# A change to a kernel

A Trainium2 kernel in raw Bass. Each change is traced through the code before it is run; then its result is given, and at the end why.

## The inputs

From the reference program:

~~~python
D_MODEL = 2048
BATCH = 1
SEQ = 256
DEPTH = 1
DEC_BATCH = 1
DEC_SEQ = 64
PAST_LEN = 128
CHUNK = 64
N_PAST_CHUNKS = 8
A_REACH = N_PAST_CHUNKS * CHUNK
HEAD_DIM = 128
H_A = 8
H_B = 8
W_A = H_A * HEAD_DIM
W_B = H_B * HEAD_DIM
REL_CLIP = 128
N_REL = 2 * REL_CLIP + 1
D_FF = 4 * D_MODEL
D_PLE = 256
Q_BLOCK = 128
RMS_EPS = 1e-6
D_IN = 3 * W_A + 3 * W_B + H_B + 2 * D_MODEL
SPLITS = [int(s) for s in np.cumsum([W_A, W_A, W_A, W_B, W_B, W_B, H_B, D_MODEL])]
SCALE = HEAD_DIM ** -0.5
NEG = -1e30
kernel_name = 'hybrid_chunkband_fox_stream_step'
_drawn_inputs = setup_inputs
def setup_inputs(seed: int = 0) -> dict:
    key = jax.random.key(seed)
    ks = jax.random.split(key, 32)
    f32 = jnp.float32
    la = min(A_REACH, PAST_LEN)
    def nrm(k, shape, scale=1.0):
        return jax.random.normal(k, shape, f32) * scale
    def gain(k, shape):
        return 1.0 + 0.05 * jax.random.normal(k, shape, f32)
    return {
        'x_prompt': nrm(ks[0], (BATCH, SEQ, D_MODEL)),
        'x_sample': nrm(ks[1], (DEC_BATCH, DEC_SEQ, D_MODEL)),
        'p_prompt': nrm(ks[2], (DEPTH, BATCH, SEQ, D_PLE)),
        'p_sample': nrm(ks[3], (DEPTH, DEC_BATCH, DEC_SEQ, D_PLE)),
        'cache_a_k': nrm(ks[4], (DEPTH, DEC_BATCH, la, H_A, HEAD_DIM)),
        'cache_a_v': nrm(ks[5], (DEPTH, DEC_BATCH, la, H_A, HEAD_DIM)),
        'cache_b_k': nrm(ks[6], (DEPTH, DEC_BATCH, PAST_LEN, H_B, HEAD_DIM)),
        'cache_b_v': nrm(ks[7], (DEPTH, DEC_BATCH, PAST_LEN, H_B, HEAD_DIM)),
        'cache_b_logf': jax.nn.log_sigmoid(3.0 + nrm(ks[8], (DEPTH, DEC_BATCH, PAST_LEN, H_B))),
        'g_mix': gain(ks[9], (DEPTH, D_MODEL)),
        'w_in': nrm(ks[10], (DEPTH, D_MODEL, D_IN), D_MODEL ** -0.5),
        'b_f': 3.0 + 0.5 * jax.random.normal(ks[11], (DEPTH, H_B), f32),
        'rel_bias': nrm(ks[12], (DEPTH, H_A, N_REL), 0.1),
        'w_a_proj': nrm(ks[13], (DEPTH, W_A, D_MODEL), W_A ** -0.5),
        'w_b_proj': nrm(ks[14], (DEPTH, W_B, D_MODEL), W_B ** -0.5),
        'w_o': nrm(ks[15], (DEPTH, D_MODEL, D_MODEL), D_MODEL ** -0.5),
        'g_mlp': gain(ks[16], (DEPTH, D_MODEL)),
        'w_up': nrm(ks[17], (DEPTH, D_MODEL, D_FF), D_MODEL ** -0.5),
        'w_down': nrm(ks[18], (DEPTH, D_FF, D_MODEL), D_FF ** -0.5),
        'g_ple': gain(ks[19], (DEPTH, D_MODEL)),
        'w_ple_gate': nrm(ks[20], (DEPTH, D_MODEL, D_MODEL), D_MODEL ** -0.5),
        'w_ple_proj': nrm(ks[21], (DEPTH, D_PLE, D_MODEL), D_PLE ** -0.5),
        'g_final': gain(ks[22], (D_MODEL,)),
    }
def setup_inputs(seed=0):
    import zlib
    import numpy as np
    out = dict(_drawn_inputs(seed))
    spreads = {}
    factors = {'cache_b_logf': 20.643, 'rel_bias': 7.67, 'g_ple': 22.38}
    for name, (base, spread) in spreads.items():
        noise = np.random.default_rng([zlib.crc32(name.encode()), seed]).standard_normal(out[name].shape)
        drawn = base * np.exp(spread * noise) if base else spread * noise
        out[name] = __import__('jax').numpy.asarray(drawn.astype(out[name].dtype))
    for name, factor in factors.items():
        out[name] = (out[name] * factor).astype(out[name].dtype)
    return out
~~~

## The kernel

This version passes the check below. Parts that the changes do not touch are left out, as marked.

~~~python
import numpy as np
import concourse.bass as bass
from concourse import mybir
F32 = mybir.dt.float32
F32R = mybir.dt.float32r
ALU = mybir.AluOpType
ACT = mybir.ActivationFunctionType
AX_X = mybir.AxisListType.X
P = 128
D_MODEL = 2048
HEADS = 8
HD = 128
PAST = 128
NEW = 64
SEQ = 256
TOK = NEW + SEQ
KEYS = PAST + TOK
KB = D_MODEL // P
D_FF = 4 * D_MODEL
QUARTERS = D_FF // D_MODEL
D_PLE = 256
CHUNK = 64
SLAB_KB = 8
SLAB = SLAB_KB * P
SLOTS = 4
EPS = 1e-6
SCALE = HD ** -0.5
NEG = -1e30
REL_CLIP = 128
BIAS_ROW = 384
S0, S1 = 0, PAST + NEW
P0, P1, P2 = S1, S1 + P, S1 + P + SEQ
UNITS = 2 * HEADS
T_UNIT = 0
T_MERGE = T_UNIT + 3 * UNITS
T_OUT = T_MERGE + 3 * KB
T_FF = T_OUT + KB
T_PLE = T_FF + QUARTERS * 2 * KB
T_GATE = T_PLE + 2
T_END = T_GATE + KB
MIX, MLP, PLE, FINAL = range(4)
HEAD = 3
HEAD_SLABS = [2 * t for t in range(HEAD)] + [2 * t + 1 for t in range(HEAD)]
HEAD_BANKS = (2, 3, 0)
X_CHUNKS = ((0, 2), (2, 2), (4, 4), (8, 4), (12, 4))
WF_GROUPS = 4
WF_STEP = P // WF_GROUPS
LAST_TOK = TOK - 2 * P
Y_BLOCKS = 4
HALF_KB = KB // 2
Y_PIECES = ((0, 0), (0, 1), (1, 0), (1, 1), (2, 0), (2, 1), (0, 2), (0, 3), (1, 2), (1, 3))
Y_COLS = (0, D_MODEL, 2 * D_MODEL)
Y_BANKS = (0, 1, 6, 7, 4 + (T_GATE + KB - 1) % 2)
SUM_BANKS = (2, 3, 4 + T_GATE % 2)
class Panel:
    def __init__(self, first, stride=0, turn=0):
        self.first, self.stride, self.turn = first, stride, turn
        self.half = first % 2
    def plus(self, n):
        return Panel(self.first + n, self.stride, self.turn)
    def count(self, per=1, add=0):
        fixed = per * self.first + add
        return fixed + self.turn * (per * self.stride) if self.stride else fixed
    def loads(self):
        fixed = 16 * (self.first // 2 + 1)
        return fixed + self.turn * (8 * self.stride) if self.stride else fixed
class Unit:
    def __init__(self, head, mixer):
        self.head, self.mixer = head, mixer
    def count(self, per=1, add=0):
        return self.head * (2 * per) + (per * self.mixer + add)
def hybrid_layer(nc, io):
    from contextlib import ExitStack
    with ExitStack() as ctx:
        def sb(name, shape, dt=F32):
            return ctx.enter_context(nc.sbuf_tensor(name, shape, dt))
        def sem(name):
            return ctx.enter_context(nc.semaphore(name))
        def under(name, shape, dt=F32):
            guard = nc.sbuf_tensor(name, shape, dt)
            t = guard.__enter__()
            guard.__exit__(None, None, None)
            return t
        w_raw = sb("w_raw", [P, SLOTS, SLAB])
        w_hi = sb("w_hi", [P, SLOTS, SLAB], F32R)
        w_lo = sb("w_lo", [P, SLOTS, SLAB], F32R)
# ... lines 87 to 90 left out
        o_lo = sb("o_lo", [P, KB * TOK], F32R)
        y_rows = under("y_rows", [P, 2 * D_MODEL + D_MODEL // 2])
        m_hi = sb("m_hi", [P, KB * TOK], F32R)
        wf_raw = sb("wf_raw", [P, KB * HEADS])
        wf = sb("wf", [P, KB * HEADS])
        m_lo = sb("m_lo", [P, KB * TOK], F32R)
        gains = sb("gains", [P, 4 * KB])
        b_f = sb("b_f", [HEADS, 1])
        ident = sb("ident", [P, P])
        ones = sb("ones", [P, P])
        rstd = sb("rstd", [P, TOK])
        mean = sb("mean", [P, TOK])
        ssq = sb("ssq", [P, TOK])
        sq = sb("sq", [P, TOK])
        eps = sb("eps", [P, 1])
        neg_max = sb("neg_max", [P, 3])
        unused = sb("unused", [P, 1])
        exp_sum = sb("exp_sum", [P, 3])
        inv_sum = sb("inv_sum", [P, 3])
        f_query = sb("f_query", [P, 3])
        tmp = sb("tmp", [P, 6 * TOK])
        h = under("h", [P, KB * TOK])
        q_t = [sb(f"q_t{m}", [P, TOK]) for m in range(2)]
        k_t = [sb(f"k_t{m}", [P, KEYS]) for m in range(2)]
        v_t = [sb(f"v_t{m}", [P, NEW + TOK]) for m in range(2)]
        v_cache = [sb(f"v_cache{m}", [P, HD]) for m in range(2)]
        v_rows = sb("v_rows", [P, 3 * HD])
        bias = [sb(f"bias{m}", [P, P2]) for m in range(2)]
        f_keys = sb("f_keys", [P, KEYS])
        probs = sb("probs", [P, P2])
        probs_t = sb("probs_t", [P, 512])
        logf = sb("logf", [HEADS, KEYS])
        f_sum = f_keys
        banks = ctx.enter_context(nc.psum_tensor("banks", [P, 8, 512], F32))
        SCORES, SAMPLE, VALUES, TURNED = 4, 5, 6, 7
        SUMS = VALUES
        GATE_BANK = 4
        FORGET = SAMPLE
        o_acc = banks[:, VALUES, 0:TOK]
        bias_rows = nc.dram_tensor("bias_rows", [HEADS, P, 2 * P], F32).ap()
        f_rows = nc.dram_tensor("f_rows", [HEADS, KEYS], F32).ap()
        def blk(t, n, count=1):
            return t[:, bass.ds(n * TOK, count * TOK)]
        def tm(n, count=1):
            return tmp[:, n * TOK:(n + count) * TOK]
        def squares(c):
            return ple_part[:, c * 4 * TOK:(c + 1) * 4 * TOK]
        def gain(which, n):
            return gains[:, bass.ds(n + which * KB, 1)]
        def f32(ap):
            return ap.bitcast(F32)
        s_slab = [sem(f"slab_loaded{i}") for i in range(SLOTS)]
        s_whi = sem("slab_hi_ready")
        s_wlo = sem("slab_lo_ready")
        s_mul = sem("slab_multiplied")
        s_acc = sem("acc_read")
        s_x = [sem(f"x_chunk_loaded{i}") for i in range(len(X_CHUNKS))]
        s_first = sem("first_quarter_loaded")
        s_first_hi = sem("first_quarter_hi_ready")
        s_first_lo = sem("first_quarter_lo_ready")
        s_wf = sem("forget_weights_loaded")
        s_wf_g = sem("forget_weights_gained")
        s_fmul = sem("forget_parts_multiplied")
        s_fcopy = sem("forget_parts_copied")
        s_fadd = sem("forget_parts_added")
        s_facc = sem("forget_logits_read")
        s_small = sem("gains_loaded")
        s_forget = sem("forget_inputs_loaded")
        s_h = sem("h_loaded")
        s_const = sem("constants_ready")
        s_zero = sem("pads_zeroed")
        s_eps = sem("eps_ready")
        s_xhi = sem("x_hi_ready")
        s_xlo = sem("x_split")
# ... lines 165 to 215 left out
        def acc_count(t, add=1):
            return t.count(1, add - (2 if t.first >= T_GATE else 0))
        def token_half(t, half):
            return t[:, half * (TOK // 2):(half + 1) * (TOK // 2)]
        def tokens_of(t, rows, block=0):
            last = block * TOK + min(rows * P + P, TOK)
            return t[:, last - P:last]
        def y_piece(n, at_bank):
            rows, group = Y_PIECES[n]
            first = Y_COLS[rows] + group * Y_BLOCKS * P
            if at_bank:
                return banks[:, Y_BANKS[n % len(Y_BANKS)], 0:Y_BLOCKS * P]
            return y_rows[:, first:first + Y_BLOCKS * P]
        def by_engine(n, e):
            return (n + 1 - e) // 2
        def after(eng, s, value):
            if not isinstance(value, int) or value > 0:
                eng.wait_ge(s, value)
        def stand(eng, s, value):
            eng.wait_ge(s, value)
            eng.sem_inc(s_pass, 1)
        block = ctx.enter_context(nc.Block())
        @block.sync
        def _(sp):
            def load_x(c):
                first, blocks = X_CHUNKS[c]
                cols = slice(first * TOK, (first + blocks) * TOK)
                sp.dma_start(h[:, cols], io["x_t"][:, cols]).then_inc(s_x[c], 16)
            def load_slab(s, slot):
                sp.dma_start(w_raw[:, slot, :], s).then_inc(s_slab[slot], 16)
            w = io["w_slabs"]
            sp.dma_start(gains[:, :], io["gains"]).then_inc(s_small, 16)
            for c in range(3):
                load_x(c)
            load_slab(w[1], 1)
            load_slab(w[2], 2)
            for c in range(3, len(X_CHUNKS)):
                load_x(c)
            load_slab(w[3], 3)
            slabs = 2 * T_END
            first = SLOTS + (slabs - SLOTS) % SLOTS
            for s in range(SLOTS, first):
                sp.wait_ge(s_wlo, s - SLOTS + 1)
                load_slab(w[s], s % SLOTS)
            with sp.Fori(0, (slabs - first) // SLOTS) as i:
                for j in range(SLOTS):
                    s = first + j
                    split = sp.snap(i * SLOTS + (s - SLOTS + 1))
                    sp.wait_ge(s_wlo, split)
                    load_slab(w[bass.ds(i * SLOTS + s, 1)].rearrange("a p n -> (a p) n"), s % SLOTS)
            for pair in range(len(Y_PIECES) // 2):
                rows, group = Y_PIECES[2 * pair]
                cols = slice(group * Y_BLOCKS * P, (group + 2) * Y_BLOCKS * P)
                src = y_rows[:, Y_COLS[rows] + cols.start:Y_COLS[rows] + cols.stop]
                sp.wait_ge(s_scaled[0], pair + 1)
                sp.wait_ge(s_scaled[1], pair + 1)
                dst = io["y"][rows * P:rows * P + P, cols] if rows < 2 else io["y_last"]
                sp.dma_start(dst, src).then_inc(s_stored, 16)
            sp.wait_ge(s_stored, 16 * (len(Y_PIECES) // 2))
        @block.tensor
        def _(pe):
            def multiply(t, hi, lo, ready=None, value=None, bank_read=False, second=None, between=None, base=0):
                pe_bank = base + t.half
                if bank_read:
                    pe.wait_ge(s_acc, t.first - 1)
                for half in range(2):
                    if half and between:
                        between()
                    pe.wait_ge(s_wlo, t.count(2, half + 1))
                    slot = 2 * t.half + half
                    for kk in range(SLAB_KB):
                        k = half * SLAB_KB + kk
                        if k == KB - 1 and ready:
                            pe.wait_ge(ready, value)
                        bank = pe_bank if second is None or half == 0 else second
                        out = banks[:, bank, 0:TOK]
                        ws = slice(kk * P, (kk + 1) * P)
                        xs = slice(k * TOK, (k + 1) * TOK)
                        lo_k, hi_k = (0, KB - 1) if second is None else (half * SLAB_KB, half * SLAB_KB + SLAB_KB - 1)
                        nc.tensor.matmul(out, w_hi[:, slot, ws], hi[:, xs], start=k == lo_k, stop=False)
                        nc.tensor.matmul(out, w_hi[:, slot, ws], lo[:, xs], start=False, stop=False)
                        mm = nc.tensor.matmul(out, w_lo[:, slot, ws], hi[:, xs], start=False, stop=k == hi_k)
                    mm.then_inc(s_mul, 1)
            def token_sums(n, value):
                pe.wait_ge(s_ssq, value)
                nc.tensor.matmul(banks[:, SUMS, 0:TOK], ones[:, :], ssq[:, :], start=True, stop=True).then_inc(s_sum, 1)
            def scores(u):
                m = u.mixer
                q, k, v = q_t[m], k_t[m], v_t[m]
                pe.wait_ge(s_acc, u.count(3, T_UNIT + 3))
                pe.wait_ge(s_ld[m], u.head * 80 + 80)
                after(pe, s_logit, u.count(2))
                nc.tensor.matmul(banks[:, SCORES, 0:P], q[:, NEW:NEW + P], k[:, S1:S1 + P], start=True, stop=True)
                nc.tensor.matmul(banks[:, SCORES, P:P + SEQ], q[:, NEW + P:TOK], k[:, S1:KEYS], start=True, stop=True)
                nc.tensor.matmul(banks[:, SAMPLE, S0:S1], q[:, 0:P], k[:, 0:S1], start=True, stop=True).then_inc(s_score, 1)
            def turn(u, whole):
                pe.wait_ge(s_prob, u.count(3, 2 if whole else 1))
                after(pe, s_tcopy, u.count())
                b = banks[:, TURNED, 0:3 * P]
                tr = nc.tensor.transpose(b[:, 0:P], probs[:, P0:P1], ident[:, :])
                if whole:
                    nc.tensor.transpose(b[:, P:2 * P], probs[:, P1:P1 + P], ident[:, :])
                    tr = nc.tensor.transpose(b[:, 2 * P:3 * P], probs[:, P1 + P:P2], ident[:, :])
                tr.then_inc(s_turn, 1)
            def attend(u):
                pe.wait_ge(s_tcopy, u.count(1, 1))
                pe.wait_ge(s_sturned, u.count(1, 1))
                pe.wait_ge(s_vrows, u.count(1, 1))
                after(pe, s_olo, u.count())
                vc = v_cache[u.mixer]
                new, first, second = (v_rows[:, j * HD:(j + 1) * HD] for j in range(3))
                nc.tensor.matmul(o_acc[:, 0:NEW], vc[:, :], probs_t[:, 0:NEW], start=True, stop=False)
                nc.tensor.matmul(o_acc[:, 0:NEW], new, probs_t[:, NEW:P], start=False, stop=True)
                nc.tensor.matmul(o_acc[:, NEW:NEW + P], first, probs_t[:, P:2 * P], start=True, stop=True)
                nc.tensor.matmul(o_acc[:, NEW + P:TOK], first, probs_t[:, 2 * P:3 * P], start=True, stop=False)
                nc.tensor.matmul(o_acc[:, NEW + P:TOK], second, probs_t[:, 3 * P:4 * P], start=False, stop=True).then_inc(s_pv, 1)
            def mix_in(t, between=None, bank_read=False):
                multiply(t, x_hi, x_lo, between=between, bank_read=bank_read)
            def unit(t, earlier, before, whole=False):
                mix_in(t)
                if earlier:
                    attend(earlier)
                scores(before)
                mix_in(t.plus(1))
                mix_in(t.plus(2), between=lambda: turn(before, whole))
            def merge(t, first=False):
                multiply(t, o_hi, o_lo, s_olo if first else None, UNITS, second=2 + t.half)
            def head_step(t, k, slot):
                out = banks[:, HEAD_BANKS[t], 0:TOK]
                ws, xs = slice(k % SLAB_KB * P, (k % SLAB_KB + 1) * P), slice(k * TOK, (k + 1) * TOK)
                nc.tensor.matmul(out, w_hi[:, slot, ws], x_hi[:, xs], start=k == 0, stop=False)
                nc.tensor.matmul(out, w_hi[:, slot, ws], x_lo[:, xs], start=False, stop=False)
                return nc.tensor.matmul(out, w_lo[:, slot, ws], x_hi[:, xs], start=False, stop=k == KB - 1)
            def forget_parts():
                for first in range(0, KB, WF_GROUPS):
                    for g in range(WF_GROUPS):
                        k = first + g
                        out = banks[g * WF_STEP:g * WF_STEP + HEADS, FORGET, 0:TOK]
                        mm = nc.tensor.matmul(out, wf[:, k * HEADS:(k + 1) * HEADS], blk(h, k), start=first == 0, stop=first + WF_GROUPS == KB)
                mm.then_inc(s_fmul, 1)
            pe.wait_ge(s_idle, 1)
            for cols in (512,) * 13 + (256,) * 4:
                nc.tensor.matmul(banks[:, TURNED, 0:cols], blk(m_lo, 8, 2)[:, 0:P], blk(m_lo, 8, 2)[:, 0:cols], start=True, stop=True)
            for half in range(2):
                for t in range(HEAD):
                    s = half * HEAD + t
                    for k in range(half * SLAB_KB, (half + 1) * SLAB_KB):
                        if t == 0:
                            pe.wait_ge(s_xlo, k + 1)
                        if s == 0 and k == 0:
                            pe.wait_ge(s_first_lo, 1)
                        elif k % SLAB_KB == (SLAB_KB // 2 if s == 0 else 0):
                            pe.wait_ge(s_wlo, s + 1)
                        mm = head_step(t, k, s % SLOTS)
                    mm.then_inc(s_mul, 1)
                    if s == HEAD:
                        pe.wait_ge(s_wf_g, 1)
                        forget_parts()
            pe.wait_ge(s_const, 3)
            token_sums(0, 1)
            mix_in(Panel(T_UNIT + 3))
            pe.wait_ge(s_facc, 1)
            scores(Unit(0, 0))
            mix_in(Panel(T_UNIT + 4))
            mix_in(Panel(T_UNIT + 5))
            turn(Unit(0, 0), True)
# ... lines 382 to 390 left out
            def last_scores():
                attend(Unit(HEADS - 1, 0))
                scores(last)
# ... lines 394 to 406 left out
            with pe.Fori(0, KB // 2) as i:
                for j in range(2):
                    multiply(Panel(T_OUT + j, 2, i), m_hi, m_lo, None if j else s_mlo, KB)
            def up(t, first=False):
                multiply(t, x_hi, x_lo, s_xlo if first else None, 2 * KB)
            def down(t, quarter):
                multiply(t, o_hi, o_lo, None if t.half == (T_FF + 1) % 2 else s_olo, quarter * KB + 2 * KB)
# ... lines 414 to 445 left out
            def gate(t, between=None):
                multiply(t, x_hi, x_lo, between=between, base=GATE_BANK)
# ... lines 448 to 472 left out
            def keep_busy(count):
                for n in range(count):
                    nc.tensor.transpose(banks[:, Y_BANKS[-1], 0:P], ident[:, :], ident[:, :])
# ... lines 476 to 495 left out
        def _(act):
            def split_weights(t, halves=(0, 1)):
                for half in halves:
                    slot = 2 * t.half + half
                    act.wait_ge(s_slab[slot], t.loads())
                    after(act, s_mul, t.count(2, half - SLOTS + 1))
                    nc.scalar.activation(w_hi[:, slot, :], w_raw[:, slot, :], ACT.Copy).then_inc(s_whi, 1)
            def split_slab(s):
                act.wait_ge(s_slab[s % SLOTS], 16 * (s // SLOTS + 1))
                after(act, s_mul, s - SLOTS + 1)
                nc.scalar.activation(w_hi[:, s % SLOTS, :], w_raw[:, s % SLOTS, :], ACT.Copy).then_inc(s_whi, 1)
            def root(n):
                act.wait_ge(s_sum, n)
                nc.scalar.activation(mean[:, :], banks[:, SUMS, 0:TOK], ACT.Sqrt, bias=eps[:, :], scale=1.0 / D_MODEL).then_inc(s_root, 1)
            def ready_root():
                nc.scalar.activation(unused[:, :], ones[:, 0:1], ACT.Sqrt)
            def load_unit(u):
# ... lines 513 to 516 left out
                def head(t):
                    return t[bass.ds(i, 1)].rearrange("a p n -> (a p) n")
# ... lines 519 to 523 left out
                else:
                    after(act, s_bias[1], i * 3)
                    act.dma_start(f_keys[:, :], f_rows[bass.ds(i, 1), :].broadcast_to([P, KEYS])).then_inc(s_ld[1], 16)
                    act.dma_start(f_query[:, 1:3], bass.AP(tensor=f_rows.tensor, offset=i * KEYS + S1,
                                                           ap=[[1, P], [P, 2]]),
                                  allow_slow_non_contiguous=True).then_inc(s_ld[1], 16)
                    act.dma_start(f_query[0:NEW, 0:1], bass.AP(tensor=f_rows.tensor, offset=i * KEYS + PAST,
                                                               ap=[[1, NEW], [1, 1]]),
                                  allow_slow_non_contiguous=True).then_inc(s_ld[1], 16)
                act.dma_start(k_t[m][:, 0:PAST], head(io["k_cache_t"][m])).then_inc(s_ld[m], 16)
                act.dma_start(v_cache[m][:, :], head(io["v_cache"][m])).then_inc(s_ld[m], 16)
            def store_kv(u):
                m, i = u.mixer, u.head
                act.wait_ge(s_acc, u.count(3, T_UNIT + 3))
                for j, src in ((0, k_t[m][:, PAST:KEYS]), (1, v_t[m][:, NEW:NEW + TOK])):
                    out = io["kv_t"][2 * m + j][bass.ds(i, 1)].rearrange("a p n -> (a p) n")
                    act.dma_start(out, src).then_inc(s_kv[m], 16)
            def exps(u):
                after(act, s_inv, u.count())
                for n, (rows, c, a, b) in enumerate(((P, 1, P0, P1), (P, 2, P1, P2), (NEW, 0, S0, S1))):
                    act.wait_ge(s_max, u.count(3, n + 1))
                    nc.scalar.activation(probs[0:rows, a:b], probs[0:rows, a:b], ACT.Exp, bias=neg_max[0:rows, c:c + 1],
                                         accum_out=exp_sum[0:rows, c:c + 1]).then_inc(s_exp, 1)
            def copy_turned(u, whole=False):
                act.wait_ge(s_turn, u.count(1, 1))
                after(act, s_pv, u.count())
                cols = 3 * P if whole else P
                nc.scalar.activation(probs_t[:, P:P + cols], banks[:, TURNED, 0:cols], ACT.Copy).then_inc(s_tcopy, 1)
            def split_output(u):
                stand(act, s_pv, u.count(1, 1))
                nc.scalar.activation(blk(o_hi, u.head + HEADS * u.mixer), o_acc, ACT.Copy).then_inc(s_ohi, 1)
            quarter_cols = SLAB // 2
            act.dma_start(w_raw[:, 0, 0:quarter_cols], io["w_slabs"][0][:, 0:quarter_cols]).then_inc(s_first, 16)
            act.dma_start(w_raw[:, 0, quarter_cols:SLAB], io["w_slabs"][0][:, quarter_cols:SLAB]).then_inc(s_slab[0], 16)
            act.dma_start(wf_raw[:, :], io["w_forget"]).then_inc(s_wf, 16)
            act.dma_start(b_f[:, :], io["b_f"]).then_inc(s_forget, 16)
            act.dma_start(logf[:, 0:PAST], io["logf_cache_t"]).then_inc(s_forget, 16)
            act.wait_ge(s_const, 3)
            ready_root()
            act.wait_ge(s_small, 16)
            for c, (first, blocks) in enumerate(X_CHUNKS):
                act.wait_ge(s_x[c], 16)
                for n in range(first, first + blocks):
                    nc.scalar.activation(blk(x_hi, n), blk(h, n), ACT.Copy, scale=gain(MIX, n)).then_inc(s_xhi, 1)
                if c == 0:
                    act.wait_ge(s_first, 16)
                    nc.scalar.activation(w_hi[:, 0, 0:quarter_cols], w_raw[:, 0, 0:quarter_cols], ACT.Copy).then_inc(s_first_hi, 1)
                elif c == 1:
                    act.wait_ge(s_slab[0], 16)
                    nc.scalar.activation(w_hi[:, 0, quarter_cols:SLAB], w_raw[:, 0, quarter_cols:SLAB], ACT.Copy).then_inc(s_whi, 1)
                elif c == 2:
                    split_slab(1)
                    split_slab(2)
            split_slab(3)
            def square(c):
                nc.scalar.activation(squares(c), blk(h, 4 * c, 4), ACT.Square).then_inc(s_sqa, 1)
            square(0)
            square(1)
            split_slab(4)
            square(2)
            square(3)
            split_slab(5)
            rel = io["rel_rows"]
            act.dma_start(bias_rows, bass.AP(tensor=rel.tensor, offset=P - 1, ap=[[BIAS_ROW, HEADS], [-1, P], [1, 2 * P]])).then_inc(s_brow, 16)
            act.dma_start(io["rolled"][0], io["cache_a_k"][PAST - CHUNK:PAST, :]).then_inc(s_out, 16)
            act.dma_start(io["rolled"][1], io["cache_a_v"][PAST - CHUNK:PAST, :]).then_inc(s_out, 16)
            split_weights(Panel(3))
            act.wait_ge(s_fmul, 1)
            for g in range(1, WF_GROUPS):
                nc.scalar.activation(tm(2 + g)[0:HEADS], banks[g * WF_STEP:g * WF_STEP + HEADS, FORGET, 0:TOK], ACT.Copy).then_inc(s_fcopy, 1)
            root(1)
            act.wait_ge(s_xlo, KB)
            act.wait_ge(s_ssq, 1)
            act.wait_ge(s_brow, 16)
# ... lines 598 to 608 left out
            act.dma_start(f_rows, f_sum[0:HEADS, :]).then_inc(s_fst, 16)
            act.dma_start(io["logf_t"], logf[:, PAST:KEYS]).then_inc(s_out, 16)
            split_weights(Panel(7), (0,))
            copy_turned(Unit(0, 0), True)
# ... lines 613 to 615 left out
            def unit(t, earlier, before, this, whole=False):
                split_weights(t.plus(2))
                split_output(earlier)
                store_kv(before)
                exps(before)
                load_unit(this)
                split_weights(t.plus(3))
                split_weights(t.plus(4), (0,))
                copy_turned(before, whole)
                split_weights(t.plus(4), (1,))
# ... lines 626 to 633 left out
            def sigmoid(t, src, dst):
                act.wait_ge(s_acc, acc_count(t))
                nc.scalar.activation(tm(dst), tm(src), ACT.Sigmoid).then_inc(s_gate, 1)
            def merged(n):
                stand(act, s_merged, n + 1)
                nc.scalar.activation(blk(m_hi, n), tm(4), ACT.Copy).then_inc(s_mhi, 1)
            def merge(t, n):
                split_weights(t.plus(2))
                sigmoid(t, 0, 1)
                split_weights(t.plus(3))
                sigmoid(t.plus(1), 2, 3)
                split_weights(t.plus(4))
                merged(n)
# ... lines 647 to 670 left out
            def residual(t, n, which):
                stand(act, s_acc, acc_count(t))
                nc.scalar.activation(blk(x_hi, n), blk(h, n), ACT.Copy, scale=gain(which, n)).then_inc(s_xhi, 1)
# ... lines 674 to 678 left out
            def hidden(t, number, n):
                split_weights(t.plus(2))
                stand(act, s_sqr, number + 1)
                nc.scalar.activation(blk(o_hi, n), tm(1), ACT.Copy).then_inc(s_ohi, 1)
# ... lines 683 to 722 left out
            def gate(t, n, ahead):
                if ahead:
                    split_weights(t.plus(2))
                sigmoid(t, 0, 1)
                stand(act, s_sq, n + (2 * KB + 1))
                nc.scalar.activation(blk(h, n), blk(h, n), ACT.Copy, scale=gain(FINAL, n)).then_inc(s_hg, 1)
# ... lines 729 to 746 left out
        def _(dve):
            def split_weights(t, halves=(0, 1)):
                for half in halves:
                    slot = 2 * t.half + half
                    dve.wait_ge(s_whi, t.count(2, half + 1))
                    nc.vector.tensor_tensor(w_lo[:, slot, :], w_raw[:, slot, :], f32(w_hi[:, slot, :]), ALU.subtract).then_inc(s_wlo, 1)
            def summed(t, base=0):
                dve.wait_ge(s_mul, t.count(2, 2))
                return banks[:, base + t.half, 0:TOK]
            def inverse_rms(n):
                dve.wait_ge(s_root, n)
                nc.vector.reciprocal(rstd[:, :], mean[:, :]).then_inc(s_rstd, 1)
                dve.wait_ge(s_rstd, n)
            def split_input(n, which, number):
                dve.wait_ge(s_xhi, number + 1)
                nc.vector.scalar_tensor_tensor(out=blk(x_lo, n), in0=blk(h, n), scalar=gain(which, n), in1=f32(blk(x_hi, n)),
                                               op0=ALU.mult, op1=ALU.subtract).then_inc(s_xlo, 1)
# ... lines 764 to 786 left out
            def invert(u):
                dve.wait_ge(s_exp, u.count(3, 3))
                after(dve, s_prob, u.count(3))
                nc.vector.reciprocal(inv_sum[:, :], exp_sum[:, :]).then_inc(s_inv, 1)
            def split_output(u):
                dve.wait_ge(s_ohi, u.count(1, 1))
                n = u.head + HEADS * u.mixer
                nc.vector.tensor_tensor(blk(o_lo, n), o_acc, f32(blk(o_hi, n)), ALU.subtract).then_inc(s_olo, 1)
            def by_block(t, first, count, stride, at):
                return t[:, first:first + count * stride].rearrange("p (n c) -> p n c", n=count)[:, :, at:at + 32]
            def turn_values(u, rows=range(4)):
                if 0 in rows:
                    after(dve, s_pv, u.count())
                    dve.wait_ge(s_acc, u.count(3, T_UNIT + 3))
                for i in rows:
                    for j in range(4):
                        src = by_block(v_t[u.mixer][32 * i:32 * i + 32], 0, 3, P, 32 * j)
                        tr = nc.vector.transpose(by_block(v_rows[32 * j:32 * j + 32], 0, 3, P, 32 * i), src)
                if 3 in rows:
                    tr.then_inc(s_vrows, 1)
            def turn_second(u):
                dve.wait_ge(s_prob, u.count(3, 2))
                after(dve, s_pv, u.count())
                for i in range(4):
                    for j in range(4):
                        src = by_block(probs[32 * i:32 * i + 32], P1, 2, P, 32 * j)
                        nc.vector.transpose(by_block(probs_t[32 * j:32 * j + 32], 2 * P, 2, P, 32 * i), src)
            def turn_sample(u):
                dve.wait_ge(s_prob, u.count(3, 3))
                after(dve, s_pv, u.count())
                for i in range(NEW // 32):
                    for j in range(4):
                        src = by_block(probs[32 * i:32 * i + 32, 32 * j:32 * j + P], 0, 2, NEW, 0)
                        tr = nc.vector.transpose(by_block(probs_t[32 * j:32 * j + 32], 0, 2, NEW, 32 * i), src)
                tr.then_inc(s_sturned, 1)
            def split_slab(s):
                dve.wait_ge(s_whi, s + 1)
                nc.vector.tensor_tensor(w_lo[:, s % SLOTS, :], w_raw[:, s % SLOTS, :], f32(w_hi[:, s % SLOTS, :]), ALU.subtract).then_inc(s_wlo, 1)
            nc.vector.memset(f32(blk(m_lo, 8, 2)[:, 0:512]), 0.0).then_inc(s_idle, 1)
            nc.vector.memset(exp_sum[:, :], 1.0).then_inc(s_zero, 1)
            nc.vector.memset(eps[:, :], EPS).then_inc(s_eps, 1)
            dve.wait_ge(s_small, 16)
            quarter_cols = SLAB // 2
            for c, (first, blocks) in enumerate(X_CHUNKS):
                for n in range(first, first + blocks):
                    split_input(n, MIX, n)
                if c == 0:
                    dve.wait_ge(s_first_hi, 1)
                    nc.vector.tensor_tensor(w_lo[:, 0, 0:quarter_cols], w_raw[:, 0, 0:quarter_cols], f32(w_hi[:, 0, 0:quarter_cols]),
                                            ALU.subtract).then_inc(s_first_lo, 1)
                elif c == 1:
                    dve.wait_ge(s_whi, 1)
                    nc.vector.tensor_tensor(w_lo[:, 0, quarter_cols:SLAB], w_raw[:, 0, quarter_cols:SLAB], f32(w_hi[:, 0, quarter_cols:SLAB]),
                                            ALU.subtract).then_inc(s_wlo, 1)
                elif c == 2:
                    split_slab(1)
                    split_slab(2)
            split_slab(3)
            dve.wait_ge(s_wf, 16)
            nc.vector.tensor_tensor(wf[:, :].rearrange("p (k c) -> p k c", c=HEADS), wf_raw[:, :].rearrange("p (k c) -> p k c", c=HEADS),
                                    gains[:, MIX * KB:(MIX + 1) * KB].unsqueeze(2).broadcast_to([P, KB, HEADS]), ALU.mult).then_inc(s_wf_g, 1)
            dve.wait_ge(s_sqa, 2)
            nc.vector.tensor_tensor(squares(0), squares(0), squares(1), ALU.add).then_inc(s_sqd, 1)
            split_slab(4)
            dve.wait_ge(s_sqa, 4)
            nc.vector.tensor_tensor(squares(2), squares(2), squares(3), ALU.add).then_inc(s_sqd, 1)
            dve.wait_ge(s_sqd, 2)
            nc.vector.tensor_tensor(squares(0), squares(0), squares(2), ALU.add).then_inc(s_sqd, 1)
# ... lines 855 to 861 left out
            def head_sum(t):
                dve.wait_ge(s_mul, HEAD + t + 1)
                return banks[:, HEAD_BANKS[t], 0:TOK]
            lf = [tm(n)[0:HEADS] for n in range(6)]
# ... lines 866 to 868 left out
            nc.vector.tensor_tensor(lf[0], lf[1], rstd[0:HEADS, :], ALU.mult).then_inc(s_facc, 1)
            dve.wait_ge(s_xlo, KB)
            dve.wait_ge(s_ssq, 1)
            dve.wait_ge(s_fmul, 1)
# ... lines 873 to 878 left out
            def step(ins, n):
                ins.then_inc(s_fdve, 1)
                dve.wait_ge(s_fdve, n)
# ... lines 882 to 937 left out
            def gate_logits(t, dst, base=0):
                nc.vector.tensor_tensor(tm(dst), summed(t, base), rstd[:, :], ALU.mult).then_inc(s_acc, 1)
            def merge(t, n):
                acc = summed(t)
                dve.wait_ge(s_gate, n * 2 + 2)
                nc.vector.tensor_tensor(tm(4), acc, tm(1), ALU.mult).then_inc(s_branch, 1)
                nc.vector.tensor_tensor(tm(5), banks[:, 2 + t.half, 0:TOK], tm(3), ALU.mult).then_inc(s_acc, 1)
                dve.wait_ge(s_branch, n + 1)
                dve.wait_ge(s_acc, acc_count(t))
                nc.vector.tensor_tensor(tm(4), tm(4), tm(5), ALU.add).then_inc(s_merged, 1)
                dve.wait_ge(s_mhi, n + 1)
                nc.vector.tensor_tensor(blk(m_lo, n), tm(4), f32(blk(m_hi, n)), ALU.subtract).then_inc(s_mlo, 1)
            def merge_all(t, n):
                gate_logits(t, 0)
                split_weights(t.plus(2))
                gate_logits(t.plus(1), 2)
                split_weights(t.plus(3))
                merge(t.plus(2), n)
                split_weights(t.plus(4))
# ... lines 957 to 976 left out
            def add_to_h(t, n):
                nc.vector.tensor_tensor(blk(h, n), summed(t), blk(h, n), ALU.add).then_inc(s_acc, 1)
# ... lines 979 to 985 left out
            def hidden(t, number, n):
                acc = summed(t)
                nc.vector.scalar_tensor_tensor(out=tm(0), in0=acc, scalar=0.0, in1=rstd[:, :],
                                               op0=ALU.max, op1=ALU.mult).then_inc(s_acc, 1)
                dve.wait_ge(s_ohi, number + (UNITS + 1))
                nc.vector.tensor_tensor(blk(o_lo, n), tm(1), f32(blk(o_hi, n)), ALU.subtract).then_inc(s_olo, 1)
# ... lines 992 to 1034 left out
            def gate(t, n, ahead):
                gate_logits(t, 0, GATE_BANK)
                if ahead:
                    split_weights(t.plus(2))
                dve.wait_ge(s_gate, n + (2 * KB + 1))
                nc.vector.tensor_tensor(tm(2), tm(1), blk(ple_part, n), ALU.mult).then_inc(s_plep, 1)
                dve.wait_ge(s_plep, n + 1)
                nc.vector.tensor_tensor(blk(h, n), blk(h, n), tm(2), ALU.add).then_inc(s_hfin, 1)
# ... lines 1043 to 1091 left out
            def normalise(u):
                stand(pool, s_inv, u.count(1, 1))
                for rows, c, a, e in ((P, 1, P0, P1), (P, 2, P1, P2), (NEW, 0, S0, S1)):
                    nc.gpsimd.tensor_scalar(probs[0:rows, a:e], probs[0:rows, a:e], inv_sum[0:rows, c:c + 1], None, ALU.mult).then_inc(s_prob, 1)
# ... lines 1096 to 1109 left out
            def add_squares(done, ready, value, blocks=KB):
                pool.wait_ge(s_sum, done + 1)
                nc.gpsimd.memset(ssq[:, :], 0.0).then_inc(s_sqp, 1)
                pool.wait_ge(s_sqp, cleared[done])
                with pool.Fori(0, blocks) as n:
                    stand(pool, s_ssq, n + (done * KB + 1))
                    stand(pool, ready, n + value)
                    nc.gpsimd.tensor_tensor(sq[:, :], blk(h, n), blk(h, n), ALU.mult).then_inc(s_sq, 1)
                    pool.wait_ge(s_sq, n + (done * KB + 1))
                    nc.gpsimd.tensor_tensor(ssq[:, :], ssq[:, :], sq[:, :], ALU.add).then_inc(s_ssq, 1)
# ... lines 1120 to 1134 left out
def slabs_of(w):
    rows, cols = w.shape
    s = w.reshape(rows // SLAB, SLAB_KB, P, cols // P, P).transpose(3, 0, 2, 1, 4)
    return s.reshape(cols // P, rows // SLAB, P, SLAB)
def kernel(**inputs):
# ... lines 1140 to 1146 left out
    def put(first, panels):
        slabs[2 * first:2 * first + 2 * len(panels)] = panels.reshape(-1, P, SLAB)
# ... lines 1149 to 1161 left out
    put(T_PLE, proj.reshape(2, 2, P, SLAB))
    put(T_GATE, slabs_of(a["w_ple_gate"][0]))
    slabs[0:2 * HEAD] = slabs[HEAD_SLABS]
    def by_block(sample, prompt):
        t = np.concatenate([sample.reshape(NEW, -1), prompt.reshape(SEQ, -1)], 0)
        return np.ascontiguousarray(t.T.reshape(-1, P, TOK).transpose(1, 0, 2).reshape(P, -1))
    gains = np.stack([a["g_mix"][0], a["g_mlp"][0], a["g_ple"][0], a["g_final"]], 0)
    table = a["rel_bias"][0][:, ::-1]
    rel = np.concatenate([np.repeat(table[:, 0:1], REL_CLIP - 1, 1), table], 1)[:, 0:BIAS_ROW]
    arrays = {
        "w_slabs": slabs,
        "w_forget": np.ascontiguousarray(w_forget),
        "x_t": by_block(a["x_sample"], a["x_prompt"]),
        "p_t": by_block(a["p_sample"], a["p_prompt"]),
        "gains": np.ascontiguousarray(gains.reshape(4, KB, P).transpose(2, 0, 1).reshape(P, 4 * KB)),
        "b_f": np.ascontiguousarray(a["b_f"].reshape(HEADS, 1)),
        "rel_rows": np.ascontiguousarray(rel),
        "logf_cache_t": np.ascontiguousarray(a["cache_b_logf"][0, 0].T),
        "k_cache_t": np.ascontiguousarray(np.stack([a["cache_a_k"][0, 0], a["cache_b_k"][0, 0]]).transpose(0, 2, 3, 1)),
        "v_cache": np.ascontiguousarray(np.stack([a["cache_a_v"][0, 0], a["cache_b_v"][0, 0]]).transpose(0, 2, 1, 3)),
        "cache_a_k": np.ascontiguousarray(a["cache_a_k"].reshape(PAST, wa)),
# ... lines 1183 to 1192 left out
    io = {n: nc.dram_tensor("in_" + n, v.shape, F32, kind="ExternalInput").ap() for n, v in arrays.items()}
    io |= {n: nc.dram_tensor("out_" + n, s, F32, kind="ExternalOutput").ap() for n, s in outputs.items()}
# ... lines 1195 to 1201 left out
    def prompt(t):
        return np.ascontiguousarray(t[NEW:])[None, None]
    def sample(t):
        return np.ascontiguousarray(t[0:NEW])[None, None]
    def band(j):
        return np.concatenate([rolled[j], kv[j][0:NEW]], 0)[None, None]
# ... lines 1208 to 1211 left out
~~~

## The check

Each version is built for the chip and then run in the instruction-level simulator with its race detector on. The run must end, and the outputs must be finite and agree with the reference within bounds. A version can fail by a data race, a semaphore race, a deadlock, NaN or inf, wrong values, a read of memory that it has not written, or a refusal by the build. The simulator fills memory that was never written with NaN and refuses most reads of bytes that still belong to an earlier tile.

## Change 1, to the kernel above

~~~diff
--- before.py
+++ after.py
@@ -42,7 +42,9 @@
 HEAD = 3
 HEAD_SLABS = [2 * t for t in range(HEAD)] + [2 * t + 1 for t in range(HEAD)]
 HEAD_BANKS = (2, 3, 0)
-X_CHUNKS = ((0, 2), (2, 2), (4, 4), (8, 4), (12, 4))
+X_CHUNKS = ((0, 1), (1, 1), (2, 2), (4, 4), (8, 4), (12, 4))
+HALF_BLOCKS = SLAB_KB // 2
+HALF_SLAB = SLAB // 2
 WF_GROUPS = 4
 WF_STEP = P // WF_GROUPS
 LAST_TOK = TOK - 2 * P
@@ -94,7 +96,6 @@
         wf_raw = sb("wf_raw", [P, KB * HEADS])
         wf = sb("wf", [P, KB * HEADS])
         m_lo = sb("m_lo", [P, KB * TOK], F32R)
-        gains = sb("gains", [P, 4 * KB])
         b_f = sb("b_f", [HEADS, 1])
         ident = sb("ident", [P, P])
         ones = sb("ones", [P, P])
@@ -109,7 +110,9 @@
         inv_sum = sb("inv_sum", [P, 3])
         f_query = sb("f_query", [P, 3])
         tmp = sb("tmp", [P, 6 * TOK])
-        h = under("h", [P, KB * TOK])
+        gains_h = under("gains_h", [P, 4 * KB + KB * TOK])
+        gains, h = gains_h[:, 0:4 * KB], gains_h[:, 4 * KB:]
+        gains_kept = sb("gains_kept", [P, 4 * KB])
         q_t = [sb(f"q_t{m}", [P, TOK]) for m in range(2)]
         k_t = [sb(f"k_t{m}", [P, KEYS]) for m in range(2)]
         v_t = [sb(f"v_t{m}", [P, NEW + TOK]) for m in range(2)]
@@ -145,16 +148,15 @@
         s_mul = sem("slab_multiplied")
         s_acc = sem("acc_read")
         s_x = [sem(f"x_chunk_loaded{i}") for i in range(len(X_CHUNKS))]
-        s_first = sem("first_quarter_loaded")
-        s_first_hi = sem("first_quarter_hi_ready")
-        s_first_lo = sem("first_quarter_lo_ready")
+        s_half = [sem(f"first_half_slab_loaded{i}") for i in range(HEAD)]
+        s_half_hi = sem("first_half_slab_hi_ready")
+        s_half_lo = sem("first_half_slab_lo_ready")
         s_wf = sem("forget_weights_loaded")
         s_wf_g = sem("forget_weights_gained")
         s_fmul = sem("forget_parts_multiplied")
         s_fcopy = sem("forget_parts_copied")
         s_fadd = sem("forget_parts_added")
         s_facc = sem("forget_logits_read")
-        s_small = sem("gains_loaded")
         s_forget = sem("forget_inputs_loaded")
         s_h = sem("h_loaded")
         s_const = sem("constants_ready")
@@ -244,14 +246,16 @@
             def load_slab(s, slot):
                 sp.dma_start(w_raw[:, slot, :], s).then_inc(s_slab[slot], 16)
             w = io["w_slabs"]
-            sp.dma_start(gains[:, :], io["gains"]).then_inc(s_small, 16)
-            for c in range(3):
+            sp.dma_start(gains_h[:, 0:4 * KB + TOK], io["gains_x"]).then_inc(s_x[0], 16)
+            for c in range(1, 4):
                 load_x(c)
-            load_slab(w[1], 1)
-            load_slab(w[2], 2)
-            for c in range(3, len(X_CHUNKS)):
-                load_x(c)
+            for s in range(HEAD):
+                sp.dma_start(w_raw[:, s, HALF_SLAB:SLAB], w[s][:, HALF_SLAB:SLAB]).then_inc(s_slab[s], 16)
+            load_x(4)
             load_slab(w[3], 3)
+            load_x(5)
+            sp.dma_start(b_f[:, :], io["b_f"]).then_inc(s_forget, 16)
+            sp.dma_start(logf[:, 0:PAST], io["logf_cache_t"]).then_inc(s_forget, 16)
             slabs = 2 * T_END
             first = SLOTS + (slabs - SLOTS) % SLOTS
             for s in range(SLOTS, first):
@@ -326,8 +330,7 @@
                 new, first, second = (v_rows[:, j * HD:(j + 1) * HD] for j in range(3))
                 nc.tensor.matmul(o_acc[:, 0:NEW], vc[:, :], probs_t[:, 0:NEW], start=True, stop=False)
                 nc.tensor.matmul(o_acc[:, 0:NEW], new, probs_t[:, NEW:P], start=False, stop=True)
-                nc.tensor.matmul(o_acc[:, NEW:NEW + P], first, probs_t[:, P:2 * P], start=True, stop=True)
-                nc.tensor.matmul(o_acc[:, NEW + P:TOK], first, probs_t[:, 2 * P:3 * P], start=True, stop=False)
+                nc.tensor.matmul(o_acc[:, NEW:TOK], first, probs_t[:, P:3 * P], start=True, stop=False)
                 nc.tensor.matmul(o_acc[:, NEW + P:TOK], second, probs_t[:, 3 * P:4 * P], start=False, stop=True).then_inc(s_pv, 1)
             def mix_in(t, between=None, bank_read=False):
                 multiply(t, x_hi, x_lo, between=between, bank_read=bank_read)
@@ -354,25 +357,35 @@
                         mm = nc.tensor.matmul(out, wf[:, k * HEADS:(k + 1) * HEADS], blk(h, k), start=first == 0, stop=first + WF_GROUPS == KB)
                 mm.then_inc(s_fmul, 1)
             pe.wait_ge(s_idle, 1)
-            for cols in (512,) * 13 + (256,) * 4:
+            for cols in (512,) * 10 + (256,) * 2:
                 nc.tensor.matmul(banks[:, TURNED, 0:cols], blk(m_lo, 8, 2)[:, 0:P], blk(m_lo, 8, 2)[:, 0:cols], start=True, stop=True)
-            for half in range(2):
+            for first in range(0, SLAB_KB, HALF_BLOCKS):
                 for t in range(HEAD):
-                    s = half * HEAD + t
-                    for k in range(half * SLAB_KB, (half + 1) * SLAB_KB):
+                    for k in range(first, first + HALF_BLOCKS):
                         if t == 0:
                             pe.wait_ge(s_xlo, k + 1)
-                        if s == 0 and k == 0:
-                            pe.wait_ge(s_first_lo, 1)
-                        elif k % SLAB_KB == (SLAB_KB // 2 if s == 0 else 0):
-                            pe.wait_ge(s_wlo, s + 1)
-                        mm = head_step(t, k, s % SLOTS)
-                    mm.then_inc(s_mul, 1)
-                    if s == HEAD:
-                        pe.wait_ge(s_wf_g, 1)
-                        forget_parts()
-            pe.wait_ge(s_const, 3)
-            token_sums(0, 1)
+                        if k == 0:
+                            pe.wait_ge(s_half_lo, t + 1)
+                        elif k == HALF_BLOCKS:
+                            pe.wait_ge(s_wlo, t + 1)
+                        mm = head_step(t, k, t)
+                    if first:
+                        mm.then_inc(s_mul, 1)
+            pe.wait_ge(s_wf_g, 1)
+            pe.wait_ge(s_x[len(X_CHUNKS) - 1], 16)
+            forget_parts()
+            for t in range(HEAD):
+                s = HEAD + t
+                for k in range(SLAB_KB, KB):
+                    if t == 0:
+                        pe.wait_ge(s_xlo, k + 1)
+                    if k == SLAB_KB:
+                        pe.wait_ge(s_wlo, s + 1)
+                    if t == HEAD - 1 and k == SLAB_KB + HALF_BLOCKS:
+                        pe.wait_ge(s_const, 3)
+                        token_sums(0, 1)
+                    mm = head_step(t, k, s % SLOTS)
+                mm.then_inc(s_mul, 1)
             mix_in(Panel(T_UNIT + 3))
             pe.wait_ge(s_facc, 1)
             scores(Unit(0, 0))
@@ -552,29 +565,32 @@
             def split_output(u):
                 stand(act, s_pv, u.count(1, 1))
                 nc.scalar.activation(blk(o_hi, u.head + HEADS * u.mixer), o_acc, ACT.Copy).then_inc(s_ohi, 1)
-            quarter_cols = SLAB // 2
-            act.dma_start(w_raw[:, 0, 0:quarter_cols], io["w_slabs"][0][:, 0:quarter_cols]).then_inc(s_first, 16)
-            act.dma_start(w_raw[:, 0, quarter_cols:SLAB], io["w_slabs"][0][:, quarter_cols:SLAB]).then_inc(s_slab[0], 16)
+            for s in range(HEAD):
+                act.dma_start(w_raw[:, s, 0:HALF_SLAB], io["w_slabs"][s][:, 0:HALF_SLAB]).then_inc(s_half[s], 16)
             act.dma_start(wf_raw[:, :], io["w_forget"]).then_inc(s_wf, 16)
-            act.dma_start(b_f[:, :], io["b_f"]).then_inc(s_forget, 16)
-            act.dma_start(logf[:, 0:PAST], io["logf_cache_t"]).then_inc(s_forget, 16)
             act.wait_ge(s_const, 3)
             ready_root()
-            act.wait_ge(s_small, 16)
-            for c, (first, blocks) in enumerate(X_CHUNKS):
+            def split_x(c):
+                first, blocks = X_CHUNKS[c]
                 act.wait_ge(s_x[c], 16)
                 for n in range(first, first + blocks):
                     nc.scalar.activation(blk(x_hi, n), blk(h, n), ACT.Copy, scale=gain(MIX, n)).then_inc(s_xhi, 1)
-                if c == 0:
-                    act.wait_ge(s_first, 16)
-                    nc.scalar.activation(w_hi[:, 0, 0:quarter_cols], w_raw[:, 0, 0:quarter_cols], ACT.Copy).then_inc(s_first_hi, 1)
-                elif c == 1:
-                    act.wait_ge(s_slab[0], 16)
-                    nc.scalar.activation(w_hi[:, 0, quarter_cols:SLAB], w_raw[:, 0, quarter_cols:SLAB], ACT.Copy).then_inc(s_whi, 1)
-                elif c == 2:
-                    split_slab(1)
-                    split_slab(2)
+            def split_first_half(s):
+                act.wait_ge(s_half[s], 16)
+                nc.scalar.activation(w_hi[:, s, 0:HALF_SLAB], w_raw[:, s, 0:HALF_SLAB], ACT.Copy).then_inc(s_half_hi, 1)
+            split_first_half(0)
+            split_x(0)
+            split_x(1)
+            split_x(2)
+            split_first_half(1)
+            split_first_half(2)
+            split_x(3)
+            for s in range(HEAD):
+                act.wait_ge(s_slab[s], 16)
+                nc.scalar.activation(w_hi[:, s, HALF_SLAB:SLAB], w_raw[:, s, HALF_SLAB:SLAB], ACT.Copy).then_inc(s_whi, 1)
+            split_x(4)
             split_slab(3)
+            split_x(5)
             def square(c):
                 nc.scalar.activation(squares(c), blk(h, 4 * c, 4), ACT.Square).then_inc(s_sqa, 1)
             square(0)
@@ -825,26 +841,32 @@
             nc.vector.memset(f32(blk(m_lo, 8, 2)[:, 0:512]), 0.0).then_inc(s_idle, 1)
             nc.vector.memset(exp_sum[:, :], 1.0).then_inc(s_zero, 1)
             nc.vector.memset(eps[:, :], EPS).then_inc(s_eps, 1)
-            dve.wait_ge(s_small, 16)
-            quarter_cols = SLAB // 2
-            for c, (first, blocks) in enumerate(X_CHUNKS):
+            def split_x(c):
+                first, blocks = X_CHUNKS[c]
                 for n in range(first, first + blocks):
                     split_input(n, MIX, n)
-                if c == 0:
-                    dve.wait_ge(s_first_hi, 1)
-                    nc.vector.tensor_tensor(w_lo[:, 0, 0:quarter_cols], w_raw[:, 0, 0:quarter_cols], f32(w_hi[:, 0, 0:quarter_cols]),
-                                            ALU.subtract).then_inc(s_first_lo, 1)
-                elif c == 1:
-                    dve.wait_ge(s_whi, 1)
-                    nc.vector.tensor_tensor(w_lo[:, 0, quarter_cols:SLAB], w_raw[:, 0, quarter_cols:SLAB], f32(w_hi[:, 0, quarter_cols:SLAB]),
-                                            ALU.subtract).then_inc(s_wlo, 1)
-                elif c == 2:
-                    split_slab(1)
-                    split_slab(2)
+            def split_first_half(s):
+                dve.wait_ge(s_half_hi, s + 1)
+                nc.vector.tensor_tensor(w_lo[:, s, 0:HALF_SLAB], w_raw[:, s, 0:HALF_SLAB], f32(w_hi[:, s, 0:HALF_SLAB]),
+                                        ALU.subtract).then_inc(s_half_lo, 1)
+            split_first_half(0)
+            dve.wait_ge(s_x[0], 16)
+            split_x(0)
+            split_x(1)
+            split_x(2)
+            split_first_half(1)
+            split_first_half(2)
+            split_x(3)
+            for s in range(HEAD):
+                dve.wait_ge(s_whi, s + 1)
+                nc.vector.tensor_tensor(w_lo[:, s, HALF_SLAB:SLAB], w_raw[:, s, HALF_SLAB:SLAB], f32(w_hi[:, s, HALF_SLAB:SLAB]),
+                                        ALU.subtract).then_inc(s_wlo, 1)
+            split_x(4)
             split_slab(3)
             dve.wait_ge(s_wf, 16)
             nc.vector.tensor_tensor(wf[:, :].rearrange("p (k c) -> p k c", c=HEADS), wf_raw[:, :].rearrange("p (k c) -> p k c", c=HEADS),
                                     gains[:, MIX * KB:(MIX + 1) * KB].unsqueeze(2).broadcast_to([P, KB, HEADS]), ALU.mult).then_inc(s_wf_g, 1)
+            split_x(5)
             dve.wait_ge(s_sqa, 2)
             nc.vector.tensor_tensor(squares(0), squares(0), squares(1), ALU.add).then_inc(s_sqd, 1)
             split_slab(4)
@@ -1165,15 +1187,16 @@
     def by_block(sample, prompt):
         t = np.concatenate([sample.reshape(NEW, -1), prompt.reshape(SEQ, -1)], 0)
         return np.ascontiguousarray(t.T.reshape(-1, P, TOK).transpose(1, 0, 2).reshape(P, -1))
+    x_t = by_block(a["x_sample"], a["x_prompt"])
     gains = np.stack([a["g_mix"][0], a["g_mlp"][0], a["g_ple"][0], a["g_final"]], 0)
     table = a["rel_bias"][0][:, ::-1]
     rel = np.concatenate([np.repeat(table[:, 0:1], REL_CLIP - 1, 1), table], 1)[:, 0:BIAS_ROW]
     arrays = {
         "w_slabs": slabs,
         "w_forget": np.ascontiguousarray(w_forget),
-        "x_t": by_block(a["x_sample"], a["x_prompt"]),
+        "x_t": x_t,
         "p_t": by_block(a["p_sample"], a["p_prompt"]),
-        "gains": np.ascontiguousarray(gains.reshape(4, KB, P).transpose(2, 0, 1).reshape(P, 4 * KB)),
+        "gains_x": np.ascontiguousarray(np.concatenate([gains.reshape(4, KB, P).transpose(2, 0, 1).reshape(P, 4 * KB), x_t[:, 0:TOK]], 1)),
         "b_f": np.ascontiguousarray(a["b_f"].reshape(HEADS, 1)),
         "rel_rows": np.ascontiguousarray(rel),
         "logf_cache_t": np.ascontiguousarray(a["cache_b_logf"][0, 0].T),
~~~

### Trace

1. The hunks in order.
- `X_CHUNKS`: six chunks; `HALF_BLOCKS` = 4, `HALF_SLAB` = 512.
- `gains = sb(...)` removed.
- `gains_h = under(...)`, 64 + 5120 columns; `gains`, `h` are slices; `gains_kept` added.
- `s_first*` become `s_half[0..2]`, `s_half_hi`, `s_half_lo`; `s_small` removed.
- SP: one DMA for gains and block 0 on `s_x[0]`; second halves of slabs 0 to 2; `b_f`, `logf` loads moved here.
- `attend`: two matmuls into bank `VALUES` merged.
- PE: shorter warm-up, reordered head steps, `forget_parts` and `token_sums` moved.
- ACT and DVE: reordered splits, half-slab splits.
- Host: `gains_x` replaces `gains`.

2. Which tensors share bytes with `gains` now? `under` enters and at once exits the guard, so the bytes are free again and the next `sb` calls take them. Per partition `gains_h` is 5184 × 4 = 20736 bytes, `gains` being bytes 0 to 255 and `h` bytes 256 to 20735. The next allocation is `gains_kept`, 64 × 4 = 256 bytes, which lands on bytes 0 to 255. Then `q_t[0]` (1280 bytes) starts at byte 256, the start of `h`. So q, k, v and the rest overlay `h` at the same relative offsets as before, and `gains_kept` only reserves the gain bytes. No printed line writes or reads `gains_kept`, so nothing overwrites gains when `q_t[0]` is written. This rests on allocation in address order, which the old overlay of `h` shows only as sharing, not as exact offsets.

3. Under which name are the gain bytes read later? `gain(which, n)` returns `gains[:, bass.ds(n + which * KB, 1)]`, a view of `gains_h`. They are written once, by `sp.dma_start(gains_h[:, 0:4 * KB + TOK], ...)`, under that same name. `residual` and `gate` read `gain(which, n)` and `gain(FINAL, n)` after q_t and k_t have taken over bytes 256 onward. Bytes 0 to 255 were last written as `gains_h`, so the late read meets bytes of its own tensor. The reload of `h` on `s_h` is in lines left out. Slicing a slice with `bass.ds` and a loop register is new for `gains` and `h`; the Trainium skill does not say how the builder treats it. Space is unchanged: 256 bytes moved.

4. Is every reader of gains ordered behind the load, with `s_small` gone? ACT: `split_x(0)` has `act.wait_ge(s_x[0], 16)` before its first `scale=gain(MIX, 0)`. DVE: `dve.wait_ge(s_x[0], 16)` precedes `split_x(0)` and the `wf` product. One DMA increments `s_x[0]`, so 16 is unambiguous. A remaining use of `s_small` in lines left out cannot be seen. `load_x(1..5)` cover blocks 1, 2 to 3, 4 to 7, 8 to 11, 12 to 15, disjoint from the first DMA, each on its own semaphore.

5. Slab counts. `s_slab[0..2]` each get one 16 from the second-half load, `s_slab[3]` one from `load_slab(w[3], 3)`; `split_slab(4)` waits `s_slab[0]` ≥ 32, as the count requires. ACT raises `s_whi` to 1, 2, 3 in the second-half loop and 4 in `split_slab(3)`; DVE waits `s + 1` each time and raises `s_wlo` alike. SP reloads slot 0 after `s_wlo` ≥ 1. The first-half reads of `w_raw[:, 0]` carry `s_half_hi` and `s_half_lo`, not `s_wlo`. The Trainium skill, PSUM — Partial Sum Buffer, states that the ScalarE and VectorE queues are strict FIFO and that an increment attached to an engine instruction fires at its completion; DVE's second-half op follows its three first-half ops with other work between. ACT's first-half read is closed by `dve.wait_ge(s_half_hi, s + 1)`. The old code had this same shape for slot 0; now it covers slots 1 and 2, whose reloads wait for 2 and 3.

6. PE first pass. `first` = 0: t = 0 waits `s_xlo` ≥ 1..4 and `s_half_lo` ≥ 1; t = 1, 2 wait `s_half_lo` ≥ 2, 3; columns `k % 8 * 128` span 0 to 511. `first` = 4: waits `s_xlo` ≥ 5..8 and `s_wlo` ≥ t + 1, columns 512 to 1023; `s_mul` reaches 1, 2, 3. Banks 2, 3, 0 each start at k = 0, one group per bank. `split_slab(4)` overwrites `w_hi[:, 0]` after `s_mul` ≥ 1; matmuls complete in program order, so the first-half reads are done too.

7. `forget_parts` reads `blk(h, 0..15)` and `wf`. It waits `s_wf_g` ≥ 1 and `s_x[5]` ≥ 16. Blocks 0 to 7 are covered by `s_xlo` ≥ 8. Blocks 8 to 11: DVE's `split_x(4)` waits `s_xhi` ≥ 12, which follows ACT's wait on `s_x[4]`, and precedes the `s_wf_g` increment. All sixteen blocks are ordered. DVE's chain to `s_wf_g` needs nothing from PE.

8. Second pass and deadlock. t = 0: slot 3, `s_wlo` ≥ 4, `s_xlo` ≥ 9..16, `s_mul` = 4. t = 1: slot 0, `s_wlo` ≥ 5, needing ACT `split_slab(4)` (`s_mul` ≥ 1) and DVE past `s_sqa` ≥ 2; both reachable. t = 2: slot 1, `s_wlo` ≥ 6, needing `s_mul` ≥ 2. At k = 12 `token_sums(0, 1)` waits `s_ssq` ≥ 1 while `s_mul` = 5. In the DVE stream the square sums come after `split_slab(4)` and before `head_sum`, whose waits are 4, 5, 6. The increment of `s_ssq` and DVE's `split_slab(5)` fall in lines left out; the printed inputs need only `s_sqa` ≥ 4. ACT's `split_weights(Panel(3))` waits `s_mul` ≥ 3 and 4, met before k = 12. `token_sums` writes bank 6 with `start=True`, not bank 0, so the open group survives. `root(1)` reads bank 6 while PE writes bank 0; the copies from bank 5 follow `s_fmul`. No cycle and no bank clash appear in the printed lines.

9. `attend` in bank 6. Matmuls 1 and 2 finish columns 0 to 63. The merged one has `start=True`, columns 64 to 319, moving operand `probs_t[:, 128:384]`, 256 wide on both sides. It clears the bank's bits, not its data, then sets the bits for 64 to 319. The last matmul adds onto 192 to 319, where they are set. Columns 64 to 191 equal the old third matmul. That range never sees `stop=True`, and the same page records that the last flag has no observable effect on hardware. The values are unchanged.

10. `b_f` and `logf` still add 16 each to `s_forget`; only the issuing queue changed, and the wait is in lines left out. The host array `gains_x` is 128 × 384, matching the destination. The warm-up still reads the 512 columns zeroed under `s_idle`.

11. No printed line gives a certain fault. The possible ones, in order: a build complaint about nested slices or a leftover `s_small`; a misplaced overlay of `gains`; an unseen dependency of `s_ssq`. The riskiest new access is the late read of `gains` in a freed tensor, closed by `gains_kept = sb("gains_kept", [P, 4 * KB])` taking those 256 bytes. The version is expected to pass.

Verdict before the run: it passes the check (chance of passing: 70 in 100).

### Result

The version passed the check. It also gave the right result on a Trainium2 chip.

## Why change 1 passed

A near version read memory that it had not written, or went out of bounds:

~~~text
RuntimeError: Attempt to read data for sbuf tensor h (id: 35) accessed memory that's potentially conflicting with
  - gains_x (line 83, 
~~~

From that version to this one:

~~~diff
--- before.py
+++ after.py
@@ -111,7 +111,7 @@
         f_query = sb("f_query", [P, 3])
         tmp = sb("tmp", [P, 6 * TOK])
-        gains_x = under("gains_x", [P, 4 * KB + TOK])
-        gains = sb("gains", [P, 4 * KB])
-        h = under("h", [P, KB * TOK])
+        gains_h = under("gains_h", [P, 4 * KB + KB * TOK])
+        gains, h = gains_h[:, 0:4 * KB], gains_h[:, 4 * KB:]
+        gains_kept = sb("gains_kept", [P, 4 * KB])
         q_t = [sb(f"q_t{m}", [P, TOK]) for m in range(2)]
         k_t = [sb(f"k_t{m}", [P, KEYS]) for m in range(2)]
@@ -247,5 +247,5 @@
                 sp.dma_start(w_raw[:, slot, :], s).then_inc(s_slab[slot], 16)
             w = io["w_slabs"]
-            sp.dma_start(gains_x[:, :], io["gains_x"]).then_inc(s_x[0], 16)
+            sp.dma_start(gains_h[:, 0:4 * KB + TOK], io["gains_x"]).then_inc(s_x[0], 16)
             for c in range(1, 4):
                 load_x(c)
@@ -864,8 +864,8 @@
             split_x(4)
             split_slab(3)
-            split_x(5)
             dve.wait_ge(s_wf, 16)
             nc.vector.tensor_tensor(wf[:, :].rearrange("p (k c) -> p k c", c=HEADS), wf_raw[:, :].rearrange("p (k c) -> p k c", c=HEADS),
                                     gains[:, MIX * KB:(MIX + 1) * KB].unsqueeze(2).broadcast_to([P, KB, HEADS]), ALU.mult).then_inc(s_wf_g, 1)
+            split_x(5)
             dve.wait_ge(s_sqa, 2)
             nc.vector.tensor_tensor(squares(0), squares(0), squares(1), ALU.add).then_inc(s_sqd, 1)
~~~

The riskiest place is the one DMA that brings gains and block 0 of the input together. The rule comes from the message and the check: most reads, under one tensor's name, of bytes last written under another's are refused.

In the near version `gains_x = under("gains_x", [P, 4 * KB + TOK])` was freed at once. `gains` then likely took its bytes 0 to 255 and `h` started at byte 256, so the DMA `sp.dma_start(gains_x[:, :], ...)` filled block 0 of `h` (1280 bytes per partition) under the name `gains_x`. The message names that pair: a read of `h` conflicting with `gains_x`. The instruction is not named; it is likely ACT's `blk(h, 0)` in `split_x(0)`.

This version closes it with `gains, h = gains_h[:, 0:4 * KB], gains_h[:, 4 * KB:]`. The DMA writes `gains_h[:, 0:4 * KB + TOK]`, 384 columns, and the reads of gains and block 0 are views of that same tensor, ordered by the waits on `s_x[0]` ≥ 16.

`gains_kept` likely takes the freed 256 gain bytes, so `q_t[0]` overlays `h` and not the gains; no run of a version without it is shown. The third hunk only moves DVE's `split_x(5)`, which handles blocks 12 to 15, and has no bearing on this fault. No run of the near version on a chip is shown; the fault reported is one of tensor names.

The trace in hindsight. One clause of step 8 is false, without effect on the verdict: it puts DVE's square sums after `split_slab(4)`, but the first add, behind `s_sqa` ≥ 2, comes before it. Step 3 decided it: writes and reads both go "under that same name", which is what the near version broke. It argued this for the gains; block 0 of `h`, the pair in the message, was covered only in passing, as a slice of `gains_h` in steps 1 and 2 and through the waits of step 4. Step 11 ranked the late gain read as riskiest instead. The pass settles the doubts about nested slices with `bass.ds`, a leftover `s_small`, and `s_ssq`. Step 2 rested on a guess of address-order allocation. Steps 3, 4, 8 and 10 rested partly on left-out lines: the `h` reload, other uses of `s_small`, the `s_ssq` increment, the `s_forget` wait.

To carry over. When one DMA is made to fill two SBUF buffers at once, check that the destination and every later reader are views of one tensor, not separate allocations on the same bytes. If that tensor comes from `under`, check which later allocation takes each part that must stay alive.
